# A change to a kernel

A Trainium2 kernel in raw Bass. Each change is traced through the code before it is run; then its result is given, and at the end why.

## The inputs

From the reference program:

~~~python
D_MODEL = 1024
BATCH = 1
SEQ = 1024
DEPTH = 1
DEC_BATCH = 8
DEC_SEQ = 4
PAST_LEN = 8192
PAGE_SIZE = 128
S5_WIDTH = D_MODEL // 4
S5_GROUP = 16
S5_GROUPS = S5_WIDTH // S5_GROUP
S5_STATE = 64
S5_DT_MIN = 1e-3
S5_DT_MAX = 1e-1
RW_WIDTH = D_MODEL // 2
RW_HEAD = 64
RW_HEADS = RW_WIDTH // RW_HEAD
RW_DECAY_LORA = 32
RW_AAA_LORA = 32
RW_GATE_LORA = 64
RW_COLS = 3 * RW_WIDTH + RW_DECAY_LORA + RW_AAA_LORA + RW_GATE_LORA
RW_SPLITS = (RW_WIDTH, 2 * RW_WIDTH, 3 * RW_WIDTH, 3 * RW_WIDTH + RW_DECAY_LORA,
             3 * RW_WIDTH + RW_DECAY_LORA + RW_AAA_LORA)
RW_GN_EPS = 1e-5 * RW_HEAD
HG_WIDTH = D_MODEL // 4
HG_HEAD = 64
HG_HEADS = HG_WIDTH // HG_HEAD
HG_CHUNK = 16
HG_GATE_FLOOR = 1e-30
N_BRANCH = 3
IN_COLS = S5_WIDTH + RW_COLS + 4 * HG_WIDTH + N_BRANCH * D_MODEL
D_FF = 256 * ((8 * D_MODEL // 3 + 255) // 256)
CONV_W = 3
RMS_EPS = 1e-6
F32 = jnp.float32
kernel_name = 'hybrid_s5_rwkv7_hgrn2_convffn_step'
~~~

The reference program's inputs, by name, type and shape:

~~~text
x_prompt: float32 [1, 1024, 1024]
x_sample: float32 [8, 4, 1024]
c_prompt: float32 [1, 1024]
c_sample: float32 [8, 1024]
state_s5: float32 [1, 8, 16, 64, 2]
state_rwkv_shift: float32 [1, 8, 1664]
state_rwkv: float32 [1, 8, 8, 64, 64]
state_hgrn: float32 [1, 8, 4, 64, 64]
state_ffn_conv: float32 [1, 8, 2, 5632]
w_ada: float32 [1, 1024, 6144]
b_ada: float32 [1, 6144]
g_mix: float32 [1, 1024]
g_ffn: float32 [1, 1024]
w_in: float32 [1, 1024, 6016]
s5_lambda_re: float32 [1, 16, 64]
s5_lambda_im: float32 [1, 16, 64]
s5_log_dt: float32 [1, 16]
s5_b_re: float32 [1, 16, 64, 16]
s5_b_im: float32 [1, 16, 64, 16]
s5_c_re: float32 [1, 16, 16, 64]
s5_c_im: float32 [1, 16, 16, 64]
s5_d: float32 [1, 256]
s5_w_glu: float32 [1, 256, 256]
s5_b_glu: float32 [1, 256]
rw_mu: float32 [1, 1664]
rw_w0: float32 [1, 512]
rw_w2: float32 [1, 32, 512]
rw_a0: float32 [1, 512]
rw_a2: float32 [1, 32, 512]
rw_g2: float32 [1, 64, 512]
rw_k_k: float32 [1, 512]
rw_k_a: float32 [1, 512]
rw_r_k: float32 [1, 8, 64]
rw_ln_w: float32 [1, 512]
rw_ln_b: float32 [1, 512]
hg_lb: float32 [1, 256]
hg_norm: float32 [1, 256]
w_lift_a: float32 [1, 256, 1024]
w_lift_b: float32 [1, 512, 1024]
w_lift_c: float32 [1, 256, 1024]
w_out: float32 [1, 1024, 1024]
w_up: float32 [1, 1024, 5632]
conv_w: float32 [1, 3, 5632]
conv_b: float32 [1, 5632]
w_down: float32 [1, 2816, 1024]
final_g: float32 [1024]
~~~

## The kernel

This version passes the check below. Parts that the changes do not touch are left out, as marked.

~~~python
import math
from contextlib import ExitStack
import concourse.bass as bass
from concourse import mybir
F32 = mybir.dt.float32
BF16 = mybir.dt.bfloat16
ALU = mybir.AluOpType
ACT = mybir.ActivationFunctionType
MUL, ADD, SUB, MAX = ALU.mult, ALU.add, ALU.subtract, ALU.max
P = 128
D = 1024
KT = D // P
TP = 1024
NS, LS = 8, 4
TS = NS * LS
T = TP + TS
DS = 4
MP = TP // DS
M = T // DS
G, GW = 3, T // 3
NSEQ = 1 + NS
SW = 256
NJ = 8
RC = 1664
RT = RC // P
HW = 256
FF = 2816
FT = FF // P
RCH = 64
NC = TP // RCH
DC = slice(TP, T)
RN = TP // RCH + 1
STEPS = TP // RCH + 1
LEVELS = 6
C_DECAY = math.exp(-0.5)
TWO_PI_HI = 6.28125
TWO_PI_LO = 2 * math.pi - 6.28125
ROUND = 12582912.0
PI_SAFE = 3.1415925
RMS_EPS = 1e-6
GN_EPS = 1e-5 * 64
RING_OUT = 10 * G + 8 + 4 * G + 13 * G
RING_UP = RING_OUT + 8 * G
N_SMALL = 24
HK0 = 4
HALVES = ((0, 12), (12, 22))
ROWS = (
# ... lines 48 to 53 left out
def gate_tiles(c):
    return (2 * c, 2) if c < 4 else (4 + c, 1) if c < 8 else (12 + 3 * (c - 8), 3)
def fill_parts(q):
    return [(m // KT, m % KT) for m in range(2 * KT * q // 10, 2 * KT * (q + 1) // 10)]
# ... lines 58 to 71 left out
def trunk(nc, I, O):
    ctx = ExitStack()
    def sb(name, shape, dt=F32):
        return ctx.enter_context(nc.sbuf_tensor(name, shape, dt))
    with ctx:
        XQ = 9
        hT = sb("hT", [P, KT, T])
        Y = sb("Y", [P, KT, T])
        W = sb("W", [P, 2, 4096])
        PAR = sb("PAR", [P, 3, P])
        MOD = sb("MOD", [P, 48, NSEQ])
        GSC = sb("GSC", [P, 2, KT, NSEQ])
# ... lines 84 to 102 left out
        AR = 24220
        arena = sb("arena", [P, AR])
        def carve(off, *shape):
            n = math.prod(shape)
            assert off + n <= AR, (off, shape)
            a = arena[:, off:off + n]
            if len(shape) == 1:
                return a
            names = "abcd"[:len(shape)]
            return a.rearrange(f"p ({' '.join(names)}) -> p {' '.join(names)}", **dict(zip(names, shape)))
        ps = ctx.enter_context(nc.psum_tensor("ps", [P, 8, 512], F32))
        pb = [ps[:, i, :] for i in range(8)]
        sems = {}
        def sem(name):
            if name not in sems:
                sems[name] = ctx.enter_context(nc.semaphore(name))
            return sems[name]
        def par(name, j=0, n=1, lo=0, hi=P):
            for t, rows in enumerate(ROWS):
                at = 0
                for nm, k in rows:
                    if nm == name:
                        return PAR[lo:hi, t, at + j:at + j + n]
                    at += k
            raise KeyError(name)
# ... lines 128 to 139 left out
        FIR = carve(0, NJ, DS, 32)
        wglu = carve(1024, 2, SW)
        ZH = carve(2112, 4, 2, T)
        fine, coarse = ZH[:, 2, 0, 0:1024], ZH[:, 2, 1, 0:64]
        U4 = carve(11328, NJ, M)
        SS = carve(13440, 2, NJ, M + 1)
        BB = carve(13440, 2, NJ, DS, 32)
        C0 = carve(15488, 2, NJ, 32)
        BRI = carve(16000, 2, NJ, 16)
        CRI = carve(16256, 2, 2, 2, 64)
        BBt = carve(16768, 2, NJ, 16)
        CB = carve(17024, 2, NJ, 16)
        CT = carve(17280, 2, NJ, 16)
# ... lines 153 to 157 left out
        GY = carve(21840, 2, NJ, DS, 32)
# ... lines 159 to 162 left out
        KS = carve(10560, T)
        E1, E2, E3, E4, E5, E6 = (carve(11616 + o, n) for o, n in ((0, 528), (528, 264), (792, 128), (920, 64),
                                                                   (984, 32), (1016, 16)))
        att = carve(12672, T)
        Vtok, Ktok = carve(13728, NC + 1, RCH), carve(14816, NC + 1, RCH)
        HK = carve(14816, T)
        Vseq = carve(15904, NS, RCH)
        Sc = carve(16416, NC, RCH)
        Sd = carve(17440, 2, NS, RCH)
        Sdo = carve(18464, NS, RCH)
        Hn = carve(18976, T)
        Z = [carve(1065 * i, 1065) for i in range(4)]
        ARp = carve(4260, RN, 2, RCH)
# ... lines 176 to 180 left out
        LA = carve(17700, 8, 2, RCH)
        KA = carve(18724, 8, 2, RCH)
# ... lines 183 to 188 left out
        PC = carve(22628, 16 + NS)
# ... lines 190 to 195 left out
        SR = C1[:, 0:512].rearrange("p (a b) -> p a b", a=8)
        SO = C1[:, 0:576].rearrange("p (a b) -> p a b", a=9)
        MG = carve(10496, KT, T)
# ... lines 199 to 202 left out
        UL = 2 + TP + 6 * NS
# ... lines 204 to 212 left out
        index = {(k, c): i for i, (k, c, _) in enumerate(chunks)}
# ... lines 214 to 217 left out
        def wsrc(kind, c):
# ... lines 219 to 233 left out
            if kind == "lift":
                cs = slice(512 * c, 512 * (c + 1))
                return [(0, 2, 512, I["w_lift_a"][0][:, cs]), (1024, 4, 512, I["w_lift_b"][0][:, cs]),
                        (3072, 2, 512, I["w_lift_c"][0][:, cs])]
            if kind == "out":
                return [(0, 8, 512, I["w_out"][0][:, c * 512:(c + 1) * 512])]
# ... lines 240 to 249 left out
        def wslot(i, off, n, cols):
            return W[:, i % 2, off:off + n * cols].rearrange("p (k c) -> p k c", k=n)
        def gcol(g):
            return slice(g * GW, (g + 1) * GW)
        def xrows(i):
            return P if i < 8 else TS
        def xsrc(i):
            return I["x_prompt"][0][P * i:P * (i + 1), :] if i < 8 else I["x_sample"].rearrange("n t d -> (n t) d")
        def xrow(i):
            return Y[0:P, i, 0:D] if i < 8 else xr[0:TS, 0, :]
        gst = Z[0][:, 0:T].rearrange("p (b t) -> p b t", b=3)
        gates = nc.dram_tensor("gates", [24, P, T], F32, kind="Internal").ap()
        fine = fine.rearrange("p (r j t) -> p r j t", r=2, j=NJ)
        coarse = coarse.rearrange("p (r j t) -> p r j t", r=2, j=NJ)
        ctab, stab, mtab = (Y[:, 2:8, :].rearrange("p a b -> p (a b)")[:, NJ * M * i:NJ * M * (i + 1)] for i in range(3))
        res_t = sb("res_t", [P, TS])
        ldt = sb("ldt", [NJ, 2])
        pflag = sb("pflag", [P, 1])
        LT = [C1[:, 512 * i:512 * i + 512].rearrange("p (c t) -> p c t", c=8) for i in range(2)]
        flag = sb("flag", [P, 1])
        def lt_count(j, bt, l):
            return 10 * j + 5 * bt + l
        def hg_group(n):
            return (n // 6, n % 6) if n < 24 else (n // 3 - 4, n % 3)
        def tk_count(j, bt):
            return 8 * j + 4 * bt
        def half_of(h):
            return slice(64 * h, 64 * h + 64)
        def low_half(h):
            return slice(64 * h, 64 * h + TS)
        def side(c, h):
            return half_of(h)
        def wide(b):
            return ps[:, b:b + 3, :].rearrange("p b t -> p (b t)")
        block = ctx.enter_context(nc.Block())
        @block.sync
        def _(sp):
            n_small = [0]
            def small(dst, src):
                n_small[0] += 1
                sp.dma_start(dst, src).then_inc(sem("small_in"), 16)
            def vec(a):
                while len(a.shape) > 1:
                    a = a[0] if a.shape[0] == 1 else a.rearrange("a b -> (a b)")
                return a.rearrange("(r c) -> r c", c=P)
            sp.dma_start(crow[0:1, :], I["c_prompt"]).then_inc(sem("c_in"), 16)
            sp.dma_start(crow[1:NSEQ, :], I["c_sample"]).then_inc(sem("c_in"), 16)
            def weights(i):
                k, c, _ = chunks[i]
                if i >= 2:
                    sp.wait_ge(sem("gemm_done"), signals[i - 1])
                for off, n, cols, src in wsrc(k, c):
                    sp.dma_start(wslot(i, off, n, cols), src.rearrange("(k p) c -> p k c", p=P))\
                        .then_inc(sem(f"w_in{i % 2}"), 16)
            for i in range(4):
                sp.dma_start(xrow(i), xsrc(i)).then_inc(sem("x_in0"), 16)
# ... lines 306 to 322 left out
            def load_x(i):
                sp.dma_start(xr[0:xrows(i), i % 2, :], xsrc(i)).then_inc(sem(f"x_in{i % 2}"), 16)
# ... lines 325 to 339 left out
            for t in range(2):
                for h in range(2):
                    sp.dma_start(Sd[half_of(h), t],
                                 I["state_hgrn"][0][:, 2 * t + h].rearrange("n k v -> k n v")).then_inc(sem("hs_in"), 16)
            for i in range(index[("ada", 4)], index[("rkv", 0)] + 1):
# ... lines 345 to 384 left out
        def _(pool):
            done = [0]
            def step(ins):
                done[0] += 1
                ins.then_inc(sem("pool_step"), 1)
                pool.wait_ge(sem("pool_step"), done[0])
# ... lines 391 to 395 left out
            for q in range(4):
                qp = slice(32 * q, 32 * q + 32)
                step(pool.affine_select(out=sel[qp, :], in_=sel[qp, :], compare_op=ALU.not_equal, fill=1.0, base=0,
                                        pattern=[[-1, NSEQ]], channel_multiplier=1))
            pool.memset(ones[:], 1.0).then_inc(sem("consts_ready"), 1)
# ... lines 401 to 406 left out
            for h in range(2):
                hp = slice(64 * h, 64 * h + 64)
                step(pool.affine_select(out=idS[hp], in_=idS[hp], compare_op=ALU.not_equal, fill=1.0, base=0,
                                        pattern=[[-1, RCH]], channel_multiplier=1))
# ... lines 411 to 421 left out
                for l in range(LEVELS):
                    B = 1 << l
# ... lines 424 to 452 left out
            for h in range(2):
                ct, st = prompt(j4(ctab, h)), prompt(j4(stab, h))
                A = [coarse[:, r, 4 * h:4 * h + 4, :].unsqueeze(3).to_broadcast([P, 4, 4, 64]) for r in range(2)]
                B = [fine[:, r, 4 * h:4 * h + 4, :].unsqueeze(2).to_broadcast([P, 4, 4, 64]) for r in range(2)]
# ... lines 457 to 469 left out
            def out(name, dst, src):
                stored[name] = stored.get(name, 0) + 16
                pool.dma_start(dst, src).then_inc(sem(name), 16)
# ... lines 473 to 515 left out
        def _(pe):
            readers = {}
            last_read = {}
            def take(*banks):
                for b in banks:
                    if b in last_read:
                        pe.wait_ge(sem(last_read[b][0]), last_read[b][1])
            def give(name, *banks):
                readers[name] = readers.get(name, 0) + 1
                for b in banks:
                    last_read[b] = (name, readers[name])
            def mm(out, lhsT, rhs, start=True, stop=True):
                return nc.tensor.matmul(out, lhsT, rhs, start=start, stop=stop, skip_group_check=True)
            def turn(out, in_):
                n = in_.shape[0]
                return nc.tensor.transpose(out, in_, ident[0:n, 0:n])
            ring = [0]
            def gemm(w, c0, nk, rhs, reader):
                for g in range(G):
                    b = ring[0] % 6
                    ring[0] += 1
                    take(b)
                    for k in range(nk):
                        m = mm(pb[b][:, 0:GW], w[:, k, c0:c0 + P], rhs(k)[:, gcol(g)], k == 0, k == nk - 1)
                    m.then_inc(sem("gemm_done"), 1)
                    give(reader, b)
            def arrived(i):
                pe.wait_ge(sem(f"w_in{i % 2}"), loads[i])
            def gates_part(c, n, k0, k1, b=None):
                b = 6 + n % 2 if b is None else b
                if k0 == 0:
                    arrived(index[("gate", c)])
                    take(b)
                w8 = wslot(index[("gate", c)], 0, 8, P * gate_tiles(c)[1])
                for k in range(k0, k1):
                    m = mm(pb[b][:, 0:GW], w8[:, k, P * (n // G):P * (n // G + 1)], hT[:, k, gcol(n % G)],
                           k == 0, k == KT - 1)
                if k1 == KT:
                    m.then_inc(sem("gemm_done"), 1)
                    give("gate_ev", b)
# ... lines 556 to 583 left out
            def ada_rows(c, b):
                i = index[("ada", c)]
                arrived(i)
                w = wslot(i, 0, 8, 512)
                take(b)
                for h in range(2):
                    for q in range(4):
                        m = mm(pb[b][32 * q:32 * q + 32, :], cs32[:, 4 * h + q, :], w[:, 4 * h + q, :], h == 0, h == 1)
                m.then_inc(sem("gemm_done"), 1)
                give("ada_ev", b)
            def ada_cols(c, b):
                pe.wait_ge(sem("ada_ev"), c + 1)
                rows_, at = (adaT, 4 * c) if c < 4 else (adaT2, 0)
                if c >= 4:
                    take(b)
                for q in range(4):
                    t = at + q
                    m = mm(pb[b][:, NSEQ * t:NSEQ * (t + 1)], rows_[:, c % 2, P * q:P * (q + 1)], sel[:, :])
                m.then_inc(sem("ada_done"), 1)
                if c >= 4:
                    give("mod_rest", b)
# ... lines 605 to 621 left out
            def norm(n):
                pe.wait_ge(sem("acc_ready"), n)
                take(0, 1, 2)
                for g in range(G):
                    m = mm(pb[g][:, 0:GW], ones[:], (None, sq2, sq3)[n][:, 1, gcol(g)])
                m.then_inc(sem("sq_done"), 1)
                give("rstd_ready", 0, 1, 2)
# ... lines 629 to 659 left out
            take(7)
            def rep4(b, cols, lhsT, rhs, start=True, stop=True):
                for p_ in range(DS):
                    m = mm(pb[b][32 * p_:32 * p_ + 32, cols], lhsT, rhs, start, stop)
                return m
            for q in range(4):
                m = rep4(7, slice(2 * q, 2 * q + 2), ident[:, 32 * q:32 * q + 32], par("s5_d", 0, 2))
            m.then_inc(sem("ct_turned"), 1)
            give("ct_ev", 7)
            misc = [0]
            def misc_bank():
                misc[0] += 1
                take(6 + misc[0] % 2)
                return 6 + misc[0] % 2
            def hg_tiles(c, *tiles):
                i = index[("hg", c)]
                arrived(i)
                for q in tiles:
                    gemm(wslot(i, 0, 8, 512), P * q, 8, h, "z_ev")
            hg_tiles(0, 0, 1, 2, 3)
            pe.wait_ge(sem("s5_set"), 3)
            for a in range(2):
# ... lines 682 to 684 left out
                for j in range(4 * a, 4 * a + 4):
                    o = P * (j % 4)
                    for ri in range(2):
                        rep4(b, slice(o, o + 32), BB[:, ri, j, 0, :], C0[:, ri, j, :], ri == 0, ri == 1)
                    for ri in range(2):
                        m = rep4(b, slice(o + 32, o + P), BB[:, ri, j, 0, :],
                                 GY[:, ri, j, 0:3, :].rearrange("p l c -> p (l c)"), ri == 0, ri == 1)
                m.then_inc(sem("ct_turned"), 1)
# ... lines 693 to 700 left out
            def y5(half):
                pe.wait_ge(sem("ct_ev"), 4)
                pe.wait_ge(sem("s5_scanned"), half + 1)
                for j in range(4 * half, 4 * half + 4):
                    b = misc_bank()
                    for ri in range(2):
                        mm(pb[b][:, 0:M], GY[:, ri, j, :, :].rearrange("p l c -> p (l c)"), SS[:, ri, j, 0:M],
                           ri == 0, False)
                    mm(pb[b][:, 0:M], FIR[:, j, :, :].rearrange("p o c -> p (o c)"), U4[:, j, :], False, True)\
                        .then_inc(sem("y5_done"), 1)
                    give("y5_ev", b)
            hg_tiles(1, 0, 1)
            y5(0)
            hg_tiles(1, 2)
            y5(1)
            for q in range(4):
                b = misc_bank()
                for r in range(4):
                    m = turn(pb[b][0:NSEQ, P * r:P * (r + 1)], ls5[:, q // 2, 4 * (q % 2) + r, :])
                m.then_inc(sem("s5_lturned"), 1)
                give("s5_rows", b)
            hg_tiles(1, 3)
            def to_tokens(src, b):
                take(b, b + 1, b + 2)
                for c in range(NC):
                    for hh in range(2):
                        mm(wide(b)[side(c, hh), RCH * c:RCH * (c + 1)], src[half_of(hh), RCH * c:RCH * (c + 1)],
                           idS[half_of(hh), :])
                for hh in range(2):
                    m = mm(wide(b)[low_half(hh), TP:TP + RCH], src[half_of(hh), DC], idS[half_of(hh), :])
                m.then_inc(sem("tok_done"), 1)
                give("tok_ev", b, b + 1, b + 2)
            def values_turned(t):
                pe.wait_ge(sem("z_ev"), 8 * G)
                to_tokens(ZH[:, 2, t, :], 0)
            def keys_turned(t):
                pe.wait_ge(sem("lv_ready"), 8 * t + 8)
                to_tokens(KS, 0)
            def level(t, l):
                b = 0 if l % 2 == 0 else 3
                pe.wait_ge(sem("lv_ready"), 8 * t + l + 2)
                take(b, b + 1, b + 2)
                qp = ZH[:, 0, t, :]
                for c in range(NC):
                    cs = slice(RCH * c, RCH * (c + 1))
                    for hh in range(2):
                        m = mm(wide(b)[side(c, hh), cs], KS[half_of(hh), cs], qp[half_of(hh), cs])
                if l < 2:
                    for hh in range(2):
                        m = mm(wide(b)[low_half(hh), DC], KS[half_of(hh), DC], qp[half_of(hh), DC])
                m.then_inc(sem("lv_done"), 1)
                give("lv_ev", b, b + 1, b + 2)
            def updates(t):
                pe.wait_ge(sem("tok_ev"), 2 * t + 2)
                pe.wait_ge(sem("vseq_ready"), t + 1)
                take(3, 4, 5)
                for c in range(NC):
                    for hh in range(2):
                        mm(wide(3)[half_of(hh), RCH * c:RCH * (c + 1)], Ktok[side(c, hh), c, :], Vtok[side(c, hh), c, :])
                for hh in range(2):
                    m = mm(pb[5][half_of(hh), :], Ktok[low_half(hh), NC, :],
                           Vseq[low_half(hh), :, :].rearrange("p n v -> p (n v)"))
                m.then_inc(sem("u_done"), 1)
                give("u_ev", 3, 4, 5)
            def outputs(t):
                pe.wait_ge(sem("lv_ev"), 7 * t + 7)
                pe.wait_ge(sem("hg_states"), t + 1)
                take(0, 1, 2)
                qp = ZH[:, 0, t, :]
                for c in range(NC):
                    cs = slice(RCH * c, RCH * (c + 1))
                    for hh in range(2):
                        hp = half_of(hh)
                        mm(wide(0)[hp, cs], Vtok[side(c, hh), c, :], att[side(c, hh), cs], True, c == 0)
                        if c:
                            mm(wide(0)[hp, cs], Sc[hp, c - 1, :], qp[hp, cs], False, True)
                for hh in range(2):
                    hp = half_of(hh)
                    mm(pb[2][hp, 0:TS], Vtok[low_half(hh), NC, :], att[low_half(hh), DC], True, False)
                    for n in range(NS):
                        ds = slice(LS * n, LS * (n + 1))
                        m = mm(pb[2][hp, ds], Sd[hp, t, n, :], qp[hp, TP:T][:, ds], False, n == NS - 1)
                m.then_inc(sem("o_done"), 1)
                give("o_ev", 0, 1, 2)
            def head_sums(t):
                pe.wait_ge(sem("hsq_ready"), t + 1)
                take(3, 4, 5)
                for g in range(G):
                    m = mm(pb[3 + g][:, 0:GW], hones[:], HK[:, gcol(g)])
                m.then_inc(sem("hn_done"), 1)
                give("hn_ev", 3, 4, 5)
            def gate(*ns):
                for n in ns:
                    gates_part(*hg_group(n), 0, KT)
            values_turned(0)
            pe.wait_ge(sem("s5_in"), 16 * 7)
            pe.wait_ge(sem("y5_ev"), NJ)
            for m_ in range(2):
                for g in range(G):
                    b = misc_bank()
# ... lines 801 to 835 left out
            def heads(fn):
                for hh in range(2):
                    m = fn(slice(64 * hh, 64 * hh + 64))
                return m
            for j in range(4):
# ... lines 841 to 916 left out
                        def half_mm(b, lhsT, rhs, half):
                            for c in range(4 * half, 4 * half + 4):
                                m = heads(lambda hp: mm(pb[b][hp, 64 * (c % 4):64 * (c % 4) + 64],
                                                        lhsT[hp, c, :], rhs[hp, c, :]))
                            return m
# ... lines 922 to 957 left out
                    def ahead(c):
                        bu, bd = (4, 6)[c % 2], (5, 1)[c % 2]
                        take(bu, bd)
                        heads(lambda hp: mm(pb[bu][hp, 0:64], XT[hp, c, :], X[hp, c, :], True, False))
                        heads(lambda hp: mm(pb[bd][hp, 0:64], Kt_[hp, c, :], Vt[hp, c, :], True, False))
# ... lines 963 to 975 left out
                        def y_state(hp):
                            o = pb[7][hp, 64 * c:64 * c + 64]
                            mm(o, S0[hp, :], ARp[hp, ci, 1, :], True, False)
                            return mm(o, Vt[hp, c, :], KA[hp, c, 1, :], False, False)
# ... lines 980 to 1015 left out
                def dg(hp):
                    mm(pb[0][hp, 0:64], GTs[hp, 0, :], idS[hp, :], True, False)
                    return mm(pb[0][hp, 0:64], dLK[hp, 1, 0, :], dT[hp, 0, :], False, True)
# ... lines 1019 to 1033 left out
                def dds(hp):
                    mm(pb[5][hp, :], dT[hp, 1, :], Um[hp, :, :].rearrange("p a b -> p (a b)"), True, False)
                    return mm(pb[5][hp, :], dT[hp, 2, :], Vm[hp, :, :].rearrange("p a b -> p (a b)"), False, True)
# ... lines 1037 to 1039 left out
                def dy(hp):
                    mm(pb[7][hp, 0:64], Ub[hp, :], dLK[hp, 0, 1, :], True, False)
                    return mm(pb[7][hp, 0:64], dT[hp, 0, :], dLK[hp, 1, 1, :], False, True)
# ... lines 1043 to 1101 left out
            def last_rows(n):
                pe.wait_ge(sem("cob_ready"), n + 1)
                take(7)
                for q in range(4):
                    m = turn(pb[7][0:18, P * q:P * (q + 1)], cob[:, q, :])
                m.then_inc(sem("cob_turned"), 1)
                give("conv_rows", 7)
# ... lines 1109 to 1144 left out
        def _(act):
            done = [0]
            def step(ins):
                done[0] += 1
                ins.then_inc(sem("act_step"), 1)
                act.wait_ge(sem("act_step"), done[0])
            def copy(out, in_):
                return nc.scalar.activation(out, in_, ACT.Copy)
# ... lines 1153 to 1157 left out
            def evac_x(base, beside=()):
                for i in range(XQ):
                    n = xrows(i)
                    if i in beside:
                        beside[i]()
                    for half in range(2):
                        b = 2 * (i % 3) + half
                        act.wait_ge(sem("x_half" if half == 0 else "x_turned"), XQ * base + i + 1)
                        copy((xT if base else hT)[:, 4 * half:4 * half + 4, P * i:P * i + n],
                             pb[b][:, :].rearrange("p (q t) -> p q t", q=4)[:, :, 0:n]).then_inc(sem("x_ev"), 1)
            def root(buf, n, scale=1.0, preload=True):
                if preload:
                    nc.scalar.preload_act_table_set("natural_log_exp_and_others")
                act.wait_ge(sem("var_ready"), n)
                step(nc.scalar.activation(buf, buf, ACT.Ln, scale=scale))
                nc.scalar.activation(buf, buf, ACT.Exp, scale=-0.5).then_inc(sem("rs_ready"), 1)
            def ada_copy(c, b):
                act.wait_ge(sem("gemm_done"), signals[index[("ada", c)] + 1])
                if c >= 2:
                    act.wait_ge(sem("ada_done"), c - 1)
                copy((adaT if c < 4 else adaT2)[:, c % 2, :], pb[b][:, :]).then_inc(sem("ada_ev"), 1)
            def ada_mod(c, b):
                act.wait_ge(sem("ada_done"), c + 1)
                for q in range(4):
                    t = 4 * c + q
                    m = nc.scalar.activation(MOD[:, t, :], pb[b][:, NSEQ * q:NSEQ * (q + 1)], ACT.Identity,
                                             bias=par("b_ada", t))
                m.then_inc(sem("mod_rest"), 1)
# ... lines 1186 to 1195 left out
            V = lambda k: s5v[:, k, :]
# ... lines 1197 to 1206 left out
            def modulate(n, k):
                nc.scalar.activation(hT[:, k, 0:TP], hT[:, k, 0:TP], ACT.Identity, scale=GSC[:, n, k, 0:1],
                                     bias=MOD[:, 24 * n + k, 0:1]).then_inc(sem("hp_ready"), 1)
            def norm(n):
                root(rstd2, (1, 12, 13)[n])
                if n == 2:
                    return
                act.wait_ge(sem("gsc_ready"), n + 1)
                for k in range(KT):
                    act.wait_ge(sem("xn_ready"), XQ + k + 1)
                    modulate(n, k)
# ... lines 1218 to 1223 left out
            def z_evac(dst_of, fn, count):
                for g in range(G):
                    b = ring[0] % 6
                    ring[0] += 1
                    act.wait_ge(sem("gemm_done"), count + g + 1)
                    for ins in dst_of(g, pb[b], fn):
                        m = ins
                    m.then_inc(sem("z_ev"), 1)
            def compact(dst):
                def go(g, bank, fn):
                    yield nc.scalar.activation(dst[:, gcol(g)], bank[:, 0:GW], fn)
                return go
            def split(prompt, decode):
                def go(g, bank, fn):
                    n = min(GW, TP - g * GW)
                    yield nc.scalar.activation(prompt[:, g * GW:g * GW + n], bank[:, 0:n], fn)
                    if n < GW:
                        yield nc.scalar.activation(decode, bank[:, n:GW].rearrange("p (a b) -> p a b", b=LS), fn)
                return go
# ... lines 1243 to 1247 left out
            def y5_gelu(half):
                for j in range(4 * half, 4 * half + 4):
                    act.wait_ge(sem("y5_done"), j + 1)
                    q, src = slice(32 * (j % 4), 32 * (j % 4) + 32), pb[6 + (2 * NJ + j + 1) % 2]
                    for o in range(DS):
                        m = nc.scalar.activation(Y[q, j // 4, o::DS], src[32 * o:32 * o + 32, 0:M], ACT.Gelu_apprx_tanh)
                    m.then_inc(sem("y5_ev"), 1)
# ... lines 1255 to 1267 left out
            def save_gate(c, n, bank):
                u = gate_n[0]
                gate_n[0] += 1
                tile, g = gate_tiles(c)[0] + n // G, n % G
                stage = gst[:, u % 3, :]
                act.wait_ge(sem("gemm_done"), signals[index[("gate", c)]] + n + 1)
                if u >= 3:
                    act.wait_ge(sem(f"gate_saved{u % 3}"), 16 * (u // 3))
                nc.scalar.activation(stage, bank[:, 0:GW], ACT.Sigmoid).then_inc(sem("gate_ev"), 1)
                act.wait_ge(sem("gate_ev"), u + 1)
                act.dma_start(gates[tile, :, gcol(g)], stage).then_inc(sem(f"gate_saved{u % 3}"), 16)
            def tokens(t, i, dst):
                act.wait_ge(sem("tok_done"), 2 * t + i + 1)
                copy(dst[:, :, :].rearrange("p c t -> p (c t)"), wide(0)[:, 0:TP + RCH]).then_inc(sem("tok_ev"), 1)
            def gate(*ns):
                for n in ns:
                    c, k = hg_group(n)
                    save_gate(c, k, pb[6 + k % 2])
            tokens(0, 0, Vtok)
            for m_ in range(2):
                for g in range(G):
                    n = G * m_ + g
                    act.wait_ge(sem("glu_done"), n + 1)
                    nc.scalar.activation(sg5[:, m_, gcol(g)], pb[6 + (3 * NJ + 4 + n + 1) % 2][:, 0:GW], ACT.Sigmoid,
                                         bias=par("s5_b_glu", m_)).then_inc(sem("glu_ev"), 1)
            for t in range(2):
                if t:
# ... lines 1295 to 1302 left out
                act.wait_ge(sem("o_done"), t + 1)
                nc.scalar.activation(HK, wide(0)[:, 0:T], ACT.Square).then_inc(sem("hsq_ready"), 1)
                gate(12 * t + 9)
                root(Hn, 2 + t)
# ... lines 1307 to 1317 left out
            def zplace(z):
                return split(z[:, 1:1 + TP], z[:, 1 + TP:1065].rearrange("p (n t) -> p n t", t=LS + 1)[:, :, 1:])
# ... lines 1320 to 1327 left out
            for j in range(4):
# ... lines 1329 to 1335 left out
                act.wait_ge(sem("sum_done"), 7 * j + 1)
                nc.scalar.activation(three(T1), bank3(0), ACT.Sigmoid, bias=par("rw_w0", j)).then_inc(sem("lora_ev"), 1)
                act.wait_ge(sem("sum_done"), 7 * j + 2)
                nc.scalar.activation(three(T2), bank3(3), ACT.Sigmoid, bias=par("rw_a0", j)).then_inc(sem("lora_ev"), 1)
                act.wait_ge(sem("kraw_ready"), j + 1)
                nc.scalar.activation(Y[:, 2 + j, :], T3, ACT.Square).then_inc(sem("ksq_ready"), 1)
# ... lines 1342 to 1388 left out
            def rows_out(n):
                act.wait_ge(sem("cob_turned"), n + 1)
                if n >= 2:
                    act.wait_ge(sem(f"conv_stored{n % 2}"), 64 * (n // 2))
                copy(cvr[0:18, n % 2, :], pb[7][0:18, :]).then_inc(sem("conv_rows"), 1)
# ... lines 1394 to 1450 left out
        def _(dve):
            counts = {}
            v = nc.vector
            def step(ins, name="dve_step"):
                counts[name] = counts.get(name, 0) + 1
                ins.then_inc(sem(name), 1)
                dve.wait_ge(sem(name), counts[name])
# ... lines 1458 to 1460 left out
            def tt(out, a, b, op):
                return v.tensor_tensor(out, a, b, op)
            def stt(out, a, s, b, op0, op1):
                return v.scalar_tensor_tensor(out=out, in0=a, scalar=s, in1=b, op0=op0, op1=op1)
            step(v.memset(xrs, 1.0))
# ... lines 1466 to 1477 left out
            V = lambda k: s5v[:, k, :]
# ... lines 1479 to 1496 left out
            def scales(n):
                gb = par(("g_mix", "g_ffn")[n], 0, KT).unsqueeze(2).to_broadcast([P, KT, NSEQ])
                step(stt(GSC[:, n], MOD[:, 24 * n + 8:24 * n + 16, :], 1.0, gb, ADD, MUL), "gsc_ready")
            def root(n):
                step(v.memset(flag[:], 0.0), "var_ready")
                dve.wait_ge(sem("rs_ready"), n)
            def squares(n, k):
                one, acc = (None, sq2, sq3)[n][:, 0, :], (None, sq2, sq3)[n][:, 1, :]
                x = xT[:, k, :]
                step(tt(one if k else acc, x, x, MUL))
                if k:
                    step(tt(acc, acc, one, ADD), "acc_ready" if k == KT - 1 else "dve_step")
            def normed(n):
                rs = rstd2
                dve.wait_ge(sem("sq_done"), n)
                step(v.tensor_scalar(three(rs), bank3(0), 1.0 / D, RMS_EPS, MUL, ADD), "rstd_ready")
                root((1, 12, 13)[n])
                for k in range(KT):
                    if n == 2:
                        step(stt(hT[:, k, :], xT[:, k, :], par("final_g", k), rs, MUL, MUL))
                    else:
                        step(tt(hT[:, k, :], xT[:, k, :], rs, MUL), "xn_ready")
            def shifted(n):
                d = hT[:, :, TP:T].rearrange("p k (n t) -> p k n t", t=LS)
                step(tt(d, d, GSC[:, n, :, 1:].unsqueeze(3).to_broadcast([P, KT, NS, LS]), MUL))
                step(tt(d, d, MOD[:, 24 * n:24 * n + KT, 1:].unsqueeze(3).to_broadcast([P, KT, NS, LS]), ADD))
                dve.wait_ge(sem("hp_ready"), HK0 + KT * n)
                step(v.memset(flag[:], 0.0), "h_ready")
# ... lines 1525 to 1551 left out
            WR, WI = 14, 19
# ... lines 1553 to 1565 left out
            step(tt(V(1), V(1), V(1), MUL))
            step(v.tensor_copy(wpw[:, 0, 0], cs))
            step(v.tensor_copy(wpw[:, 0, 1], sn))
            for l in range(1, 10):
# ... lines 1570 to 1572 left out
                step(tt(wpw[:, l, 0], V(3), V(2), SUB))
                step(stt(wpw[:, l, 1], c, 2.0, s, MUL, MUL))
            step(v.memset(flag[:], 0.0), "s5_set")
            flat3 = lambda x: x.rearrange("p a b c -> p (a b c)")
# ... lines 1577 to 1588 left out
            def powers(x, l0):
                w = [s5v[:, k + l0:k + l0 + DS, :].rearrange("p l j -> p j l").unsqueeze(3)
                     .to_broadcast([P, NJ, DS, 16]) for k in (WR, WI)]
                xx = [x[:, ri].unsqueeze(2).to_broadcast([P, NJ, DS, 16]) for ri in range(2)]
                for k, (a, b) in enumerate(((0, 0), (1, 1), (0, 1), (1, 0))):
                    step(tt(prods[:, k], xx[a], w[b], MUL))
            powers(CB, 0)
            for gi in range(2):
                hp, cols = slice(64 * gi, 64 * gi + 64), slice(16 * gi, 16 * gi + 16)
                step(tt(BB[hp, 0, :, :, cols], prods[hp, 0], prods[hp, 1], SUB))
                step(tt(BB[hp, 1, :, :, cols], prods[hp, 2], prods[hp, 3], ADD))
# ... lines 1600 to 1613 left out
            for gi in range(2):
                hp = slice(64 * gi, 64 * gi + 64)
                step(v.tensor_copy(CT[hp].rearrange("p r (a b) c -> p (r a) b c", a=2), cps[hp, :, :, gi, :]),
                     "dve_step" if gi == 0 else "ct_ev")
            dve.wait_ge(sem("ct_turned"), 2)
            step(v.tensor_copy(ddv.rearrange("p (a q) -> p a q", a=2), pb[7][:, 0:8].rearrange("p (q a) -> p a q", a=2)), "ct_ev")
            powers(CT, 1)
            for gi in range(2):
                hp, cols = slice(64 * gi, 64 * gi + 64), slice(16 * gi, 16 * gi + 16)
                step(tt(GY[hp, 0, :, :, cols], prods[hp, 0], prods[hp, 1], SUB))
                step(stt(GY[hp, 1, :, :, cols], prods[hp, 2], -1.0, prods[hp, 3], MUL, SUB))
                step(v.tensor_copy(C0[hp, 0, :, cols], CT[hp, 0]))
                step(v.tensor_scalar(C0[hp, 1, :, cols], CT[hp, 1], -1.0, None, MUL))
# ... lines 1627 to 1635 left out
            for a in range(2):
                dve.wait_ge(sem("ct_turned"), a + 3)
                kern = pb[(10 * G - 4 * G + a) % 6].rearrange("p (j l c) -> p j l c", j=4, l=DS)
                js = slice(4 * a, 4 * a + 4)
                for p_ in range(DS):
                    qp, o = slice(32 * p_, 32 * p_ + 32), DS - 1 - p_
                    if p_:
                        step(v.tensor_copy(FIR[qp, js, o + 1:DS, :], kern[qp, :, 1:p_ + 1, :]))
                    step(tt(FIR[qp, js, o, :], kern[qp, :, 0, :], dI[qp, js, :], ADD), "ct_ev" if p_ == DS - 1 else "dve_step")
            dve.wait_ge(sem("tab_ready"), 2)
            tab = lambda x, h: x[:, 4 * M * h:4 * M * (h + 1)]
            m3 = lambda x: x.rearrange("p (j m) -> p j m", j=4)
            for h in range(2):
                js = slice(4 * h, 4 * h + 4)
                tc, ts, mg = (tab(x, h) for x in (ctab, stab, mtab))
                dve.wait_ge(sem("e_ev"), 8 * (h + 1))
# ... lines 1652 to 1681 left out
            def gated(t):
                f_ = ZH[:, 1, t, :]
                step(v.tensor_scalar(f_, f_, low[:, 3, t:t + 1], low[:, 0, t:t + 1], MUL, ADD))
                step(v.tensor_scalar(KS, f_, -1.0, 1.0, MUL, ADD), "lv_ready")
                step(v.tensor_scalar(f_, f_, 1e-30, None, MAX))
            def pick(mask, b, decode):
                if decode:
                    step(v.copy_predicated(att[:, DC], mask[:, 0:TS].bitcast(words), wide(b)[:, DC]))
                step(v.copy_predicated(chunks_of(att), over(mask, NC), chunks_of(wide(b))), "lv_ev")
            def levels(t):
                qp, E = ZH[:, 0, t, :], (ZH[:, 1, t, :], E1, E2, E3, E4, E5, E6)
                dve.wait_ge(sem("lv_done"), 7 * t + 1)
                step(tt(qp, qp, E[0], MUL), "lv_ready")
                pick(idS[:], 3, True)
                for l in range(LEVELS):
                    n, r = (T if l < 2 else TP), 1 << l
                    pair = lambda x: x[:, 0:n].rearrange("p (b i r) -> p b i r", i=2, r=r)
                    e = E[l][:, 0:n // r].rearrange("p (b i) -> p b i", i=2)
                    left, right = (e[:, :, i].unsqueeze(2).to_broadcast([P, n // (2 * r), r]) for i in range(2))
                    dve.wait_ge(sem("lv_done"), 7 * t + l + 2)
                    step(tt(pair(qp)[:, :, 1], pair(qp)[:, :, 1], left, MUL))
                    step(tt(pair(KS)[:, :, 0], pair(KS)[:, :, 0], right, MUL), "lv_ready")
                    step(tt(E[l + 1][:, 0:n // (2 * r)], e[:, :, 0], e[:, :, 1], MUL))
                    pick(m_lt[:, l, :], 0 if l % 2 == 0 else 3, l < 2)
            def carried(t):
                dve.wait_ge(sem("hs_in"), 64)
                if t:
                    dve.wait_ge(sem("hg_stored"), 64)
                step(tt(Sdo[:], Sd[:, t], E2[:, 256:264].unsqueeze(2).to_broadcast([P, NS, RCH]), MUL))
                dve.wait_ge(sem("u_done"), t + 1)
                u = chunks_of(wide(3))
                step(v.tensor_copy(Sc[:, 0, :], u[:, 0]))
                for c in range(1, NC):
                    step(stt(Sc[:, c, :], Sc[:, c - 1, :], E6[:, c:c + 1], u[:, c], MUL, ADD),
                         "hg_states" if c == NC - 1 else "dve_step")
                step(tt(Sdo[:].rearrange("p n v -> p (n v)"), Sdo[:].rearrange("p n v -> p (n v)"), pb[5], ADD), "u_ev")
            def scaled(t):
                dve.wait_ge(sem("z_ev"), 10 * G)
                dve.wait_ge(sem("hn_done"), t + 1)
                step(v.tensor_scalar(three(Hn), bank3(3), 1.0 / 64, RMS_EPS, MUL, ADD), "hn_ev")
                root(2 + t)
                y = Y[:, 6 + t, :]
                step(stt(y, wide(0)[:, 0:T], par("hg_norm", t), Hn, MUL, MUL), "o_ev")
                step(tt(y, y, ZH[:, 3, t, :], MUL), "hg_done")
            dve.wait_ge(sem("y5_done"), NJ)
            step(v.memset(att[:], 0.0))
            dve.wait_ge(sem("z_ev"), 6 * G)
            for t in range(2):
                if t == 0:
                    gated(0)
                dve.wait_ge(sem("tok_ev"), 2 * t + 1)
                step(tt(Vseq[:], Vtok[:, NC, :].unsqueeze(1).to_broadcast([P, NS, RCH]),
                        m4[:, :].unsqueeze(2).to_broadcast([P, NS, RCH]), MUL), "vseq_ready")
                levels(t)
                carried(t)
                if t == 0:
                    gated(1)
                    dve.wait_ge(sem("glu_ev"), 2 * G)
                    for a in range(2):
                        step(tt(Y[:, a, :], Y[:, a, :], sg5[:, a, :], MUL))
                    dve.wait_ge(sem("s5_stored"), 32)
                scaled(t)
            dve.wait_ge(sem("hg_stored"), 128)
            zcur = lambda z: (z[:, 1:1 + TP], z[:, 1 + TP:1065].rearrange("p (n t) -> p n t", t=LS + 1)[:, :, 1:])
            zprev = lambda z: (z[:, 0:TP], z[:, 1 + TP:1065].rearrange("p (n t) -> p n t", t=LS + 1)[:, :, 0:LS])
            pads = lambda x: (x[:, 0:16, :], dec4(x[:, 16, 0:TS]))
            flat = lambda x: (x[:, 0:TP], dec4(x[:, TP:T]))
            chunked = lambda x: (x[:, 0:TP].rearrange("p (c t) -> p c t", t=RCH), dec4(x[:, TP:T]))
            def mix(z, tile, tmp, dst, name):
                step(v.memset(z[:, 0:1], 0.0))
                sc = z[:, 1 + TP:1065].rearrange("p (n t) -> p n t", t=LS + 1)
                step(v.tensor_copy(sc[:, :, 0], shT[:, tile, :]))
                for o, a, b in zip(flat(tmp), zprev(z), zcur(z)):
                    step(tt(o, a, b, SUB))
                step(v.tensor_copy(shO[:, tile, 0:1], z[:, TP:TP + 1]))
                step(v.tensor_copy(shO[:, tile, 1:], sc[:, :, LS]), "sho_ready")
                for i, (o, a, b) in enumerate(zip(dst, flat(tmp), zcur(z))):
                    if len(o.shape) == 3 and len(a.shape) == 2:
                        a, b = (x.rearrange("p (c t) -> p c t", t=RCH) for x in (a, b))
                    step(stt(o, a, par("rw_mu", tile), b, MUL, ADD), name if i else "dve_step")
            dve.wait_ge(sem("z_ev"), 11 * G)
            mix(Z[0], 12, Kc, flat(Lx), "lora_mixed")
# ... lines 1764 to 1774 left out
            for j in range(4):
# ... lines 1776 to 1781 left out
                mix(Z[3], 8 + j, C1, pads(Vp), "mixed")
                step(v.tensor_scalar(T3, Kc, par("rw_k_k", j), None, MUL), "kraw_ready")
                dve.wait_ge(sem("lora_ev"), 2 * j + 1)
                step(v.tensor_tensor_scan(C1, resets[:], T1, 0.0, MUL, ADD))
# ... lines 1786 to 1790 left out
                root(4 + 2 * j)
                step(stt(T3, T3, 2.0 ** 15, Y[:, 2 + j, :], MUL, MUL))
                dve.wait_ge(sem("decays"), 3 * (j + 1))
                for o, a, b in zip(pads(pc(0)), chunked(T3), chunked(T1)):
                    step(stt(o, a, -1.0, b, MUL, MUL))
                step(tt(T1, T3, T2, MUL))
                for o, a, b in zip(pads(Bp), chunked(T1), chunked(C1)):
                    step(tt(o, a, b, MUL))
                step(v.tensor_scalar(T2, T2, 1.0, par("rw_k_a", j), SUB, MUL))
                step(stt(Kc, T2, 1.0, Kc, ADD, MUL))
                for o, a, b in zip(pads(Kp), chunked(Kc), chunked(C1)):
                    step(tt(o, a, b, MUL))
# ... lines 1803 to 1805 left out
                step(v.tensor_copy(PC[:, 16:16 + NS], chunked(C2)[1][:, :, LS - 1]))
                step(stt(Rc, Rc, par("rw_r_k", j), Kc, MUL, MUL), "rk_ready")
                step(v.memset(S2[:, 0, :], 0.0), "pads_ready")
                dve.wait_ge(sem("sum_done"), 7 * j + 4)
# ... lines 1810 to 1812 left out
                for bt in range(2):
# ... lines 1814 to 1828 left out
                    for l in range(1, last + 1):
                        n = lt_count(j, bt, l)
                        for half in range(2):
                            hc = slice(4 * half, 4 * half + 4)
                            dve.wait_ge(sem("zt_done"), 2 * (n - 1) + half + 1)
                            zx = pb[2 + half][:, 0:256].rearrange("p (c t) -> p c t", c=4)
# ... lines 1835 to 1838 left out
                    for c in range(8):
# ... lines 1840 to 1846 left out
                        dve.wait_ge(sem("ds_done"), n + 1)
                        step(stt(S1, pb[(5, 1)[c % 2]][:, 0:64], PC[:, ci:ci + 1], SPc, MUL, ADD), "ds_ev")
                    dve.wait_ge(sem("ry_done"), 3 * j + bt + 1)
                    y = Y[:, 2 + j, :]
# ... lines 1851 to 1964 left out
def build(nc, args):
    I = dict(zip(_INS, args[:len(_INS)]))
    O = dict(zip(("y_p", "y_s", "s5_p", "sh_p", "rw_p", "hg_p", "cv_p", "s5_s", "sh_s", "rw_s", "hg_s", "cv_s"),
                 args[len(_INS):]))
    trunk(nc, I, O)
_INS = ['x_prompt', 'x_sample', 'c_prompt', 'c_sample', 'state_s5', 'state_rwkv_shift', 'state_rwkv', 'state_hgrn',
# ... lines 1971 to 1974 left out
_OUTS = [((1, 1024, 1024), 'float32'), ((8, 4, 1024), 'float32'),
# ... lines 1976 to 1979 left out
def kernel(**inputs):
# ... lines 1981 to 1986 left out
    for name in _INS:
        a = _np.ascontiguousarray(inputs[name])
        arrays[f"in_{name}_dram"] = a
        args.append(nc.dram_tensor(f"in_{name}_dram", a.shape, _mybir.dt.from_np(a.dtype), kind="ExternalInput").ap())
    for i, (shape, dtype) in enumerate(_OUTS):
        dt = _mybir.dt.from_np(_np.dtype(dtype))
        args.append(nc.dram_tensor(f"out_{i}_dram", shape, dt, kind="ExternalOutput").ap())
# ... lines 1994 to 1997 left out
~~~

## The check

Each version is built for the chip and then run in the instruction-level simulator with its race detector on. The run must end, and the outputs must be finite and agree with the reference within bounds. A version can fail by a data race, a semaphore race, a deadlock, NaN or inf, wrong values, a read of memory that it has not written, or a refusal by the build. The simulator fills memory that was never written with NaN and refuses most reads of bytes that still belong to an earlier tile. The race detector takes semaphore waits and drains, with what follows from them, as order. Queue order serves between TensorE's matmuls and transposes, except in the row-tile case below; on another engine it does not order a compute instruction's write after an earlier compute instruction's read, whatever the distance. It also counts as data races, when nothing orders them, two engines on one PSUM bank and 32-partition quadrant, reads included; two matmuls from different row tiles of one tiling mode into one bank and quadrant; and two Pool instructions in which different Q7 cores both read or both write the same 16 partitions, the cores being counted from each operand's start partition. A wait on an engine's compute instruction covers its earlier compute instructions. Most reads of SBUF or PSUM bytes last written under another tensor's name are refused, padding included.

## Change 1, to the kernel above

~~~diff
--- before.py
+++ after.py
@@ -278,7 +278,11 @@
         def low_half(h):
             return slice(64 * h, 64 * h + TS)
         def side(c, h):
-            return half_of(h)
+            return half_of(h if c % 2 == 0 else 1 - h)
+        def pos(c):
+            return NC // 2 * (c % 2) + c // 2
+        def pcol(c):
+            return slice(RCH * pos(c), RCH * (pos(c) + 1))
         def wide(b):
             return ps[:, b:b + 3, :].rearrange("p b t -> p (b t)")
         block = ctx.enter_context(nc.Block())
@@ -724,7 +728,7 @@
                 take(b, b + 1, b + 2)
                 for c in range(NC):
                     for hh in range(2):
-                        mm(wide(b)[side(c, hh), RCH * c:RCH * (c + 1)], src[half_of(hh), RCH * c:RCH * (c + 1)],
+                        mm(wide(b)[side(c, hh), pcol(c)], src[half_of(hh), RCH * c:RCH * (c + 1)],
                            idS[half_of(hh), :])
                 for hh in range(2):
                     m = mm(wide(b)[low_half(hh), TP:TP + RCH], src[half_of(hh), DC], idS[half_of(hh), :])
@@ -744,7 +748,7 @@
                 for c in range(NC):
                     cs = slice(RCH * c, RCH * (c + 1))
                     for hh in range(2):
-                        m = mm(wide(b)[side(c, hh), cs], KS[half_of(hh), cs], qp[half_of(hh), cs])
+                        m = mm(wide(b)[side(c, hh), pcol(c)], KS[half_of(hh), cs], qp[half_of(hh), cs])
                 if l < 2:
                     for hh in range(2):
                         m = mm(wide(b)[low_half(hh), DC], KS[half_of(hh), DC], qp[half_of(hh), DC])
@@ -756,7 +760,7 @@
                 take(3, 4, 5)
                 for c in range(NC):
                     for hh in range(2):
-                        mm(wide(3)[half_of(hh), RCH * c:RCH * (c + 1)], Ktok[side(c, hh), c, :], Vtok[side(c, hh), c, :])
+                        mm(wide(3)[half_of(hh), pcol(c)], Ktok[side(c, hh), pos(c), :], Vtok[side(c, hh), pos(c), :])
                 for hh in range(2):
                     m = mm(pb[5][half_of(hh), :], Ktok[low_half(hh), NC, :],
                            Vseq[low_half(hh), :, :].rearrange("p n v -> p (n v)"))
@@ -764,16 +768,19 @@
                 give("u_ev", 3, 4, 5)
             def outputs(t):
                 pe.wait_ge(sem("lv_ev"), 7 * t + 7)
-                pe.wait_ge(sem("hg_states"), t + 1)
                 take(0, 1, 2)
                 qp = ZH[:, 0, t, :]
                 for c in range(NC):
-                    cs = slice(RCH * c, RCH * (c + 1))
+                    for hh in range(2):
+                        m = mm(wide(0)[half_of(hh), pcol(c)], Vtok[side(c, hh), pos(c), :], att[side(c, hh), pcol(c)],
+                               c < 2, False)
+                m.then_inc(sem("o_part"), 1)
+                pe.wait_ge(sem("o_part"), t + 1)
+                pe.wait_ge(sem("hg_states"), t + 1)
+                for c in range(1, NC):
                     for hh in range(2):
                         hp = half_of(hh)
-                        mm(wide(0)[hp, cs], Vtok[side(c, hh), c, :], att[side(c, hh), cs], True, c == 0)
-                        if c:
-                            mm(wide(0)[hp, cs], Sc[hp, c - 1, :], qp[hp, cs], False, True)
+                        mm(wide(0)[hp, pcol(c)], Sc[hp, c - 1, :], qp[hp, RCH * c:RCH * (c + 1)], False, True)
                 for hh in range(2):
                     hp = half_of(hh)
                     mm(pb[2][hp, 0:TS], Vtok[low_half(hh), NC, :], att[low_half(hh), DC], True, False)
@@ -1710,9 +1717,9 @@
                 step(tt(Sdo[:], Sd[:, t], E2[:, 256:264].unsqueeze(2).to_broadcast([P, NS, RCH]), MUL))
                 dve.wait_ge(sem("u_done"), t + 1)
                 u = chunks_of(wide(3))
-                step(v.tensor_copy(Sc[:, 0, :], u[:, 0]))
+                step(v.tensor_copy(Sc[:, 0, :], u[:, pos(0)]))
                 for c in range(1, NC):
-                    step(stt(Sc[:, c, :], Sc[:, c - 1, :], E6[:, c:c + 1], u[:, c], MUL, ADD),
+                    step(stt(Sc[:, c, :], Sc[:, c - 1, :], E6[:, c:c + 1], u[:, pos(c)], MUL, ADD),
                          "hg_states" if c == NC - 1 else "dve_step")
                 step(tt(Sdo[:].rearrange("p n v -> p (n v)"), Sdo[:].rearrange("p n v -> p (n v)"), pb[5], ADD), "u_ev")
             def scaled(t):
@@ -1721,7 +1728,10 @@
                 step(v.tensor_scalar(three(Hn), bank3(3), 1.0 / 64, RMS_EPS, MUL, ADD), "hn_ev")
                 root(2 + t)
                 y = Y[:, 6 + t, :]
-                step(stt(y, wide(0)[:, 0:T], par("hg_norm", t), Hn, MUL, MUL), "o_ev")
+                split_y = y[:, 0:TP].rearrange("p (c i t) -> p i c t", i=2, t=RCH)
+                split_o, split_n = (x[:, 0:TP].rearrange("p (i c t) -> p i c t", i=2, t=RCH) for x in (wide(0), Hn))
+                step(stt(y[:, DC], wide(0)[:, DC], par("hg_norm", t), Hn[:, DC], MUL, MUL))
+                step(stt(split_y, split_o, par("hg_norm", t), split_n, MUL, MUL), "o_ev")
                 step(tt(y, y, ZH[:, 3, t, :], MUL), "hg_done")
             dve.wait_ge(sem("y5_done"), NJ)
             step(v.memset(att[:], 0.0))
~~~

### Trace

1. The hunks, in order.
 - Helpers: `side(c, h)` swaps halves for odd c. New `pos(c)` and `pcol(c)` give a column slot; NC = 1024/64 = 16.
 - `to_tokens`: output columns become `pcol(c)`, banks 0 to 2.
 - `level`: the same, banks 0 to 2 or 3 to 5.
 - `updates`: output columns, `Ktok` and `Vtok` indices use `pos(c)`, banks 3 and 4.
 - `outputs`: two passes over banks 0 and 1, a new semaphore `o_part`, the `hg_states` wait moved later, start flag `c < 2`.
 - `carried`: reads `u[:, pos(c)]`.
 - `scaled`: one stt becomes two, the second with permuted views.

2. Index map. pos(0)=0, pos(1)=8, pos(2)=1, pos(7)=11, pos(14)=7, pos(15)=15: a bijection on 0..15. Even chunks fill columns 0..511 (first bank), odd chunks 512..1023 (second bank). Each 64-column slot stays in one bank. Decode columns start at 1024 in the third bank, untouched.

3. `to_tokens`: do two row tiles meet in one bank and quadrant? The operands sit on rows `half_of(hh)`. First bank (c even): rows hh write half hh. Second bank (c odd): rows hh write half 1-hh. Third bank: rows hh write `low_half(hh)`. Each bank and half therefore has one row tile. Contraction operands `src[half_of(hh)]` and `idS[half_of(hh)]` share a start partition. Clear.

4. The evacuation `copy(dst..., wide(0)[:, 0:TP + RCH])` is flat, so `Vtok[side(c,hh), pos(c), :]` holds head hh of chunk c, and slot NC still holds decode. For c=1, hh=0: `src[0:64, 64:128]` goes to partitions 64..127, columns 512..575, which is `Vtok[64:128, 8]`. `updates` reads `Ktok[side(1,0), pos(1)]`, the same place. `Vseq` is built from `Vtok[:, NC, :]`, unchanged.

5. `level`: head hh's scores for chunk c land at `att[side(c,hh), pcol(c)]`, since `pick` copies chunk by chunk in slot order. Does the mask differ between halves? `idS` is built identically for both halves. The construction of `m_lt` is partly left out; the printed use masks both heads with one [P, 64] mask per level, the halves standing for the same token order, so swapped heads need the same mask. `att` is zeroed once, and each level rewrites the same positions for t=0 and t=1. Row tiles behave as in step 3.

6. `updates`: output half hh, rows `side(c,hh)`. Bank 3 has rows hh into half hh; bank 4 has rows 1-hh into half hh; one row tile each. Bank 5's decode matmuls keep their operands. Earlier writers of banks 3 and 4 finished before their readers, and `take(3, 4, 5)` waits on those readers. `carried` reads `u[:, pos(c)]` with `E6[:, c:c+1]` and `Sc[:, c]` in natural order: first u[:,0], then slot 8 for c=1, slot 15 for c=15. Values agree.

7. `outputs`, row tiles. Pass one, bank 1: rows 1-hh into half hh. Pass two, bank 1: `Sc[hp]` and `qp[hp]`, rows hh into half hh. These are different row tiles into one bank and quadrant. What orders them? `m.then_inc(sem("o_part"), 1)` sits on c=15, hh=1, the last matmul of pass one, followed by `pe.wait_ge(sem("o_part"), t + 1)`. The Trainium skill's TensorE page says matmuls complete in program order, so the final increment covers all 32. One increment per t: value 1 then 2, against waits 1 and 2; no other printed increment. The hazard is closed, and the engine waits only on its own issued work, so no cycle arises.

8. `outputs`, written bits. Start is true for c=0 (bank 0) and c=1 (bank 1), both halves. The skill's PSUM page says a first matmul clears the whole 2 KiB bank over the written quadrants. c=0, hh=0 clears bank 0 quadrants 0 and 1; hh=1 clears 2 and 3. c=2 at columns 64..127, without start, finds clear bits and overwrites; c=14 likewise at 448..511. c=1 does the same for bank 1. No later start touches banks 0 or 1 before pass two, where c=1..15 find set bits and add. c=0 gets no state term, as formerly. Its group never sees stop; the same page says the last flag has no effect, and `skip_group_check=True` is passed.

9. The moved `hg_states` wait: what did pass one rely on it for? It reads `att`, closed by `lv_ev >= 7t+7`, and `Vtok`, closed by `updates` waiting `tok_ev >= 2t+2`. The call order of `updates` and `outputs` is in omitted lines; even so, `take(0, 1, 2)` waits for the last registered readers of the banks it writes. `Sc` and `Sd` are read only after the wait. The final `qp` is written before the last `pick`, whose increment is the awaited 7t+7. For t=1, `tokens` overwriting `Vtok` follows ACT's printed `o_done` wait in the previous trip, apart from the omitted lines. `att` is rewritten only after `scaled(0)`, which waits `hn_done`.

10. Downstream. `HK` is squared from `wide(0)[:, 0:T]` in slot order, `head_sums` works column by column, so `Hn` is in slot order too. In `scaled`, token (2c+i)*64+t of y takes slot 8i+c of `wide(0)` and `Hn`; pos(2c+i)=8i+c, a match. c=3, i=1: chunk 7, slot 11. Shapes are all [P, 2, 8, 64]. DC is a separate stt on columns 1024..1055. Final `tt(y, y, ZH)` is in natural order.

11. Legality and order in `scaled`. Each stt has one PSUM input, `wide(0)`; `Hn` and the scalar are SBUF starting at partition 0. `split_y` has three free dimensions (steps 64, 128, 1) plus partitions; the skill's SBUF page names a 4-D tensor layout for operands. Printed stt calls on `GY[hp, 1, :, :, cols]` carry the same rank, although those steps could merge, so a small doubt stays. Both stt calls are stepped; `o_ev` is on the later, after the DC read of bank 2 has completed, so `give("o_ev", 0, 1, 2)` still covers all readers. ACT's read of these banks precedes `hn_done`.

12. Weighing. No fault is found. The riskiest new access is pass two's accumulation into bank 1 from the opposite row tile, closed by `pe.wait_ge(sem("o_part"), t + 1)`. Next is the `c < 2` start, which the bank-wide clear supports. Residual doubt rests on omitted users of the permuted buffers and the permuted stt pattern. The forecast is a pass.

Verdict before the run: it passes the check (chance of passing: 87 in 100).

### Result

The version was refused by the build.

~~~text
AssertionError: scalar_tensor_tensor: out lowers to [[8448, 128], [64, 2], [128, 8], [1, 64]], which has 3 free dimensions of more than one element; the compiler back end takes at most two besides the partition dimension (contiguous dimensions merge: slice or rearrange the operand so that they do, or issue one scalar_tensor_tensor per outer index) (the compiler back end: "ScalarTensorTensor instruction requires 2D or 3D inputs")
  line 1457, in trunk: @block.vector
  line 1753, in _: scaled(t)
  line 1734, in scaled: step(stt(split_y, split_o, par("hg_norm", t), split_n, MUL, MUL), "o_ev")
  line 1471, in stt: return v.scalar_tensor_tensor(out=out, in0=a, scalar=s, in1=b, op0=op0, op1=op1)
~~~

## Trying a fix

The build refuses the second stt that the change adds in `scaled`. The message's [8448, 128] is the partition dimension of `Y`, 8 * 1056 elements apart. The rest is `split_y`: i steps 64 (count 2), c steps 128 (count 8), t steps 1 (count 64). With i ahead of c, neither 64 * 8 = 512 against 128 nor 128 * 2 = 256 against 64 lets neighbours merge, so three free dimensions stay where two are allowed. Step 11 saw this rank and left it as a small doubt. The repair must keep the permuted mapping with two free dimensions per operand: one stt for each i leaves [128, 8], [1, 64] for the output, and a run of 512 for both inputs. `o_ev` must still rise once per t, on the last read. The other printed hunks pass plain slices or single slots.

~~~diff
--- before.py
+++ after.py
@@ -1732,5 +1732,7 @@
                 split_o, split_n = (x[:, 0:TP].rearrange("p (i c t) -> p i c t", i=2, t=RCH) for x in (wide(0), Hn))
                 step(stt(y[:, DC], wide(0)[:, DC], par("hg_norm", t), Hn[:, DC], MUL, MUL))
-                step(stt(split_y, split_o, par("hg_norm", t), split_n, MUL, MUL), "o_ev")
+                for i in range(2):
+                    step(stt(split_y[:, i], split_o[:, i], par("hg_norm", t), split_n[:, i], MUL, MUL),
+                         "o_ev" if i else "dve_step")
                 step(tt(y, y, ZH[:, 3, t, :], MUL), "hg_done")
             dve.wait_ge(sem("y5_done"), NJ)
~~~

Each stt now has at most two free dimensions and one PSUM input. The pass i = 0 reads bank 0 into even chunks, and i = 1 reads bank 1 into odd chunks, so all of y is covered. `o_ev` still counts one per t, after every read of banks 0 to 2. The new risk is small; the main one is a fault that the refusal hid, such as a left-out user of the slot order or the two-pass accumulation. Chance of passing: 86 in 100.

The patched version passed the check.

The run confirms the repair: two instructions per t, with `o_ev` on the last, build and pass the check (not run on a chip). It cures the fault for the check, adds no wait beyond one more step and gives up no part of the change. The try's merge test is misstated: "64 * 8 = 512 against 128" should be 128 * 8 = 1024 against 64, and "128 * 2 = 256 against 64" should be 1 * 64 = 64 against 128.

## Why change 1 failed

The deciding rule comes from the message: each `scalar_tensor_tensor` operand may keep two free dimensions after merging, and two neighbours merge only when the outer step equals the inner step times the inner count. Before the change the call took `y`, `wide(0)[:, 0:T]` and `Hn` as flat runs in token order, one free dimension each, which is within the limit. Only the output breaks it now; both inputs are contiguous and merge.

On a chip. The build refuses this version, so no program exists and nothing reaches a chip.

The trace in hindsight. Step 11 went wrong. It counted the dimensions correctly, "`split_y` has three free dimensions (steps 64, 128, 1) plus partitions", then let the 4-D tensor layout of the SBUF page stand as the limit. That layout is what an operand can encode in general; the instruction's own limit was not checked. Its comparison with `GY[hp, 1, :, :, cols]` was weak, as the step itself half said: j steps 4 * 32 = 128 and l steps 32 over a count of four, so those two merge and that call has two free dimensions. Step 10 checked the slot map and that the shapes agree, not whether they lower. Step 12's "No fault is found" and its forecast inherit the error. What steps 2, 7, 8 and 10 say of the slot map, `o_part` and the start flags agrees with the printed code, and the patched version keeps those lines and passed.

To carry over. When a change feeds a permuted view to `scalar_tensor_tensor`, merge each operand's free dimensions by step and count, and compare what is left with the instruction's own limit of two, not with the general operand layout.
